# A change to a kernel

A Trainium2 kernel in raw Bass. Each change is traced through the code before it is run; then its result is given, and at the end why.

## The inputs

From the reference program:

~~~python
D_MODEL = 1024
BATCH = 1
SEQ = 256
DEPTH = 2
HEAD_DIM = 64
SWA_HEADS = 8
SWA_KV_HEADS = 2
SWA_WINDOW = 128
SWA_BLOCK = SWA_WINDOW
RWKV_HEADS = 8
RWKV_DIM = RWKV_HEADS * HEAD_DIM
RWKV_W_LORA = 64
RWKV_A_LORA = 64
RWKV_G_LORA = 128
RWKV_GN_EPS = 64e-5
NSA_HEADS = 16
NSA_KV_HEADS = 4
CMP_LEN = 32
CMP_STRIDE = 16
CMP_HIDDEN = 256
SEL_LEN = 64
N_SEL = 8
NSA_WINDOW = 256
NSA_QBLOCK = 64
N_BRANCH = 3
D_FF = 2816
CONV_WIDTH = 3
NORM_EPS = 1e-6
N_EVEN = (DEPTH + 1) // 2
N_ODD = DEPTH // 2
SWA_Q_COLS = SWA_HEADS * HEAD_DIM
SWA_KV_COLS = SWA_KV_HEADS * HEAD_DIM
SWA_COLS = SWA_Q_COLS + 2 * SWA_KV_COLS
RWKV_SPLITS = (RWKV_DIM, RWKV_DIM, RWKV_DIM, RWKV_W_LORA, RWKV_A_LORA, RWKV_G_LORA)
RWKV_COLS = sum(RWKV_SPLITS)
HY_COLS = SWA_COLS + RWKV_COLS
HY_OUT = SWA_Q_COLS + RWKV_DIM
NSA_KV_COLS = NSA_KV_HEADS * HEAD_DIM
NSA_SPLITS = (NSA_HEADS * HEAD_DIM,) + (NSA_KV_COLS,) * 6 + (NSA_HEADS * N_BRANCH,)
NSA_COLS = sum(NSA_SPLITS)
N_MIXERS = 2
def setup_inputs(seed=0):
    out = dict(first_inputs(seed))
    for name, value in second_inputs(seed + 1).items():
        if name != "x":
            out[name + "_2"] = value
    return out
def setup_inputs(seed=0):
    import zlib
    import numpy as np
    out = dict(_drawn_inputs(seed))
    spreads = {}
    factors = {'swa_sinks': 2.867,
     'rwkv_ln_b': 5.994,
     'nsa_cmp_pos_k': 8.0,
     'ffn_conv_b': 6.701,
     'b_mod_2': 2.996,
     'ssd_conv_b_2': 8.0,
     'ssd_d_2': 8.0,
     'ssd_norm_g_2': 4.263,
     'mla_q_norm_g_2': 8.0,
     'mla_kv_norm_g_2': 8.0,
     'mla_w_uq_2': 2.71,
     'mla_q_head_g_2': 8.0,
     'mla_k_head_g_2': 8.0}
    for name, (base, spread) in spreads.items():
        noise = np.random.default_rng([zlib.crc32(name.encode()), seed]).standard_normal(out[name].shape)
        drawn = base * np.exp(spread * noise) if base else spread * noise
        out[name] = jnp.asarray(drawn.astype(out[name].dtype))
    for name, factor in factors.items():
        out[name] = (out[name] * factor).astype(out[name].dtype)
    return out
~~~

## The kernel

This version passes the check below. Parts that the changes do not touch are left out, as marked.

~~~python
import math
from contextlib import ExitStack
import numpy as np
import concourse.bass as bass
from concourse import mybir
F32 = mybir.dt.float32
F32R = mybir.dt.float32r
I32 = mybir.dt.int32
ALU = mybir.AluOpType
ACT = mybir.ActivationFunctionType
AXX = mybir.AxisListType.X
P = 128
T = 256
NT = T // P
D = 1024
KC = D // P
DFF = 2816
NF = DFF // P
# ... lines 19 to 25 left out
LEVELS = 6
# ... lines 27 to 31 left out
    col, row = i[None, :], i[:, None]
    out, at, pos = [], {}, 0
# ... lines 34 to 36 left out
        at[name] = (pos, a.shape[1])
# ... lines 38 to 71 left out
def cols(v):
    return np.asarray(v).reshape(-1, P).T
def col_chunks(w):
    w = np.asarray(w)
    n = w.shape[1] // P
    return np.ascontiguousarray(w.reshape(KC, P, n, P).transpose(2, 1, 0, 3)).reshape(n, P, CHUNK)
# ... lines 78 to 88 left out
def lay_out(i):
    i = {k: np.asarray(v) for k, v in i.items()}
    params, at, pos = [], {}, 0
# ... lines 92 to 95 left out
        at[name] = (pos, a.shape[1])
        pos += a.shape[1]
        params.append(a)
    def row(name, v):
# ... lines 100 to 110 left out
    for l in range(2):
        for j in range(3):
            add(f"conv_w{l}{j}", cols(i["ffn_conv_w"][l, j]))
        add(f"conv_b{l}", cols(i["ffn_conv_b"][l]))
    for l in range(2):
# ... lines 116 to 122 stand in the diff
    w2k = i["nsa_cmp_w2_k"][0].reshape(2, P, HD).transpose(1, 0, 2)
    add("cw2_k", np.concatenate([w2k, w2k], 2))
# ... lines 125 to 139 left out
    kc, vc, ks, vs, kw, vw = (ns[:, 1024 + 256 * j:1280 + 256 * j] for j in range(6))
    ns = np.concatenate([ns[:, 0:1024], twice(kc, 4), twice(vc, 4), twice(ks, 4), twice(kw, 4), vs, vw,
                         padded(ns[:, 2560:2608], P)], 1)
    cw1 = [i[f"nsa_cmp_w1_{kv}"][0].reshape(2, 8, 2, HD, 256).transpose(0, 2, 3, 1, 4).reshape(2, P, 2048)
           for kv in "kv"]
# ... lines 145 to 150 stand in the diff
        "positions": np.ascontiguousarray(i["positions_2"].reshape(NT, P).T),
        "w_hy_in": col_chunks(hy),
# ... lines 153 to 158 left out
        "w_mla_in": col_chunks(padded(i["mla_w_in_2"][0], 6 * P)),
        "w_uq": i["mla_w_uq_2"][0].reshape(3, P, 3, 512).transpose(2, 1, 0, 3).reshape(3, P, 1536),
# ... lines 161 to 167 stand in the diff
        for s in range(2):
            arrays[f"w_ffn{l}{s}"] = ffn_chunks(i["ffn_w_gate_2"][l, s], i["ffn_w_up_2"][l, s],
                                                i["ffn_w_down_2"][l, s])
    return {k: np.ascontiguousarray(v) for k, v in arrays.items()}, at
class Progress:
    def __init__(self, sem):
        self.sem, self.n = sem, 0
# ... lines 175 to 181 stand in the diff
    ctx = ExitStack()
    with ctx:
        def sb(name, n, dt=F32):
            return ctx.enter_context(nc.sbuf_tensor(name, [P, n], dt))
# ... lines 186 to 191 left out
        ring = sb("ring", RING * SLOT)
        rowb = sb("rowb", D)
# ... lines 194 to 199 stand in the diff
        psum = ctx.enter_context(nc.psum_tensor("psum", [P, 8, 512], F32))
        pe = Progress(ctx.enter_context(nc.semaphore("pe_done")))
        act = Progress(ctx.enter_context(nc.semaphore("act_done")))
        dve = Progress(ctx.enter_context(nc.semaphore("dve_done")))
        early_in = ctx.enter_context(nc.semaphore("early_in"))
# ... lines 205 to 215 stand in the diff
            return params[:, a:a + n]
        def cst(name):
            a, n = cat[name]
            return consts[:, a:a + n]
        x = xs_[:, :].rearrange("p (t d) -> p t d", t=NT)
        hT = hT_[:, :].rearrange("p (k t) -> p k t", k=KC)
# ... lines 222 to 228 stand in the diff
        gm = small[:, 48:56]
        def bank(b):
            return psum[:, b, :]
        def banks(b, n):
            return psum[:, b:b + n, :].rearrange("p b n -> p (b n)")
        class Region:
# ... lines 235 to 237 left out
            def take(self, n, dt=F32):
# ... lines 239 to 245 left out
        def vl(ins):
            p = dve.count(ins)
            V.wait_ge(*p)
            return p
# ... lines 250 to 253 left out
        go = (early_in, 16)
        @block.sync
        def _(sp):
            sp.dma_start(early[:, :], dram["early"]).then_inc(early_in, 16)
            for t in range(NT):
                sp.dma_start(x[:, t, :], dram["x"][:, t * D:(t + 1) * D]).then_inc(x_in[t], 16)
        @block.vector
        def _(_e):
            V.memset(eps_col, EPS)
            vl(V.memset(one_col, 1.0).then_inc(dve.sem, 1))
            V.wait_ge(*go)
        cols_set = (dve.sem, dve.n)
        @block.scalar
        def _(_e):
            A.wait_ge(*cols_set)
            al(A.activation(table_col, one_col, ACT.Sqrt).then_inc(act.sem, 1))
            A.wait_ge(*go)
        @block.tensor
        def _(_e):
            E.wait_ge(*go)
        class Ring:
            n = 0
            used = [[] for _ in range(RING)]
# ... lines 277 to 287 stand in the diff
            s = Ring.n % RING
            Ring.n += 1
# ... lines 290 to 293 left out
            def _(sp):
                for point in waits:
                    sp.wait_ge(*point)
# ... lines 297 to 299 left out
        def load_row(n):
            free = Ring.row_free
            Ring.rows += 1
            @block.sync
            def _(sp):
                sp.wait_ge(*free)
                sp.dma_start(rowb[:, :], dram["rows"][n]).then_inc(row_in, 16)
# ... lines 307 to 309 left out
            def _(_e):
                V.wait_ge(*ready)
                Ring.p = vl(V.tensor_scalar(ss, ss, scale, eps, ALU.mult, ALU.add).then_inc(dve.sem, 1))
            @block.scalar
            def _(_e):
                A.wait_ge(*Ring.p)
                Ring.p = act.count(A.activation(ss, ss, ACT.Sqrt).then_inc(act.sem, 1))
            @block.vector
            def _(_e):
                V.wait_ge(*Ring.p)
                Ring.p = vl(V.reciprocal(ss, ss).then_inc(dve.sem, 1))
# ... lines 321 to 325 left out
        def chunk_parts(at):
            return Region(at).take(2 * CHUNK, F32R).rearrange("p (a w) -> p a w", a=2)
        def load_table(func):
            @block.scalar
            def _(_e):
                al(A.activation(table_col, one_col, func).then_inc(act.sem, 1))
        PASSES = ((0, 0), (0, 1), (1, 0))
        def add_normed(done, row):
            sa = small[:, 0:NT]
            roots, added = [], []
# ... lines 336 to 343 left out
            def _(_e):
                V.wait_ge(*row)
                for t in range(NT):
# ... lines 347 to 350 left out
                    added.append(dve.count(V.tensor_tensor(x[:, t, :], x[:, t, :], htok[:, t, :], ALU.add).then_inc(dve.sem, 1)))
            return added
        def add_gated(done, row):
            added = []
            @block.vector
            def _(_e):
                V.wait_ge(*row)
                for t in range(NT):
                    V.wait_ge(*done[t])
# ... lines 360 to 366 stand in the diff
            def _(_e):
                for t in range(NT):
                    A.wait_ge(*added[t])
# ... lines 370 to 377 stand in the diff
                    V.wait_ge(*roots[t])
                    vl(V.reciprocal(sx[:, t:t + 1], sx[:, t:t + 1]).then_inc(dve.sem, 1))
# ... lines 380 to 383 left out
            def turn(ks, t, half):
                @block.tensor
                def _(_e):
                    E.wait_ge(*scaled[t + half])
# ... lines 388 to 393 left out
            def bring(k):
                @block.scalar
                def _(_e):
                    A.wait_ge(*moved[k])
                    bias = 0.0 if shift is None else shift[:, k:k + 1]
                    evacs.append(act.count(A.activation(hT[:, k, :], bank(k % 4)[:, 0:T], ACT.Identity, bias=bias,
                                                        scale=gain[:, k:k + 1]).then_inc(act.sem, 1)))
            def split(kk):
                @block.vector
                def _(_e):
                    V.wait_ge(*evacs[kk.stop - 1])
                    vl(V.tensor_copy(parts[:, 0, kk, :], hT[:, kk, :]).then_inc(dve.sem, 1))
# ... lines 406 to 414 left out
                turn((k,), 1, 1)
                bring(k)
# ... lines 417 to 424 stand in the diff
            def _(_e):
                for point in free:
# ... lines 427 to 432 left out
            def _(_e):
                A.wait_ge(*Ring.p)
                A.wait_ge(*Ring.row_free)
                Ring.p = act.count(A.activation(rowb[:, :], banks(b, 2), ACT.Copy, scale=scale).then_inc(act.sem, 1))
# ... lines 437 to 451 left out
        def projection(name, n, h, tokens=(), widths={}):
            wp = [chunk_parts(W_AT + 8192 * c) for c in range(3)]
            wp_free = [[]] * 3
            made = {}
            def prepare(c):
# ... lines 457 to 461 left out
                s, full = made["slot"], made["full"]
# ... lines 463 to 472 left out
                prepare(1)
            def pre_b(free):
# ... lines 475 to 481 stand in the diff
                    first = 2
                    @block.tensor
                    def _(_e):
                        for c in range(2):
                            E.wait_ge(*made[c][2])
                        for k in range(KC):
                            E.wait_ge(*h_pts[k])
# ... lines 489 to 497 left out
                for c in range(first, n):
# ... lines 499 to 502 left out
                    def _(_e):
# ... lines 504 to 522 left out
                        done.append(pe.count(ins.then_inc(pe.sem, 1)))
                    if c in tokens:
                        Ring.used[s] = Ring.used[s][-1:] + [done[c]] if c % 3 else [done[c]]
                    else:
                        wp_free[c % 3] = [done[c]]
                    if c:
                        freed[(c - 1) % 4] = evac(c - 1, bank(4 + (c - 1) % 4), done[c - 1])
                evac(n - 1, bank(4 + (n - 1) % 4), done[n - 1])
            return pre_a, pre_b, main
        def out_project(name, n, lhs, ready, nxt, parts_at=R_AT + 24576):
            parts = halves(parts_at, 4)
            wp = [chunk_parts(R_AT + 8192 * c) for c in range(3)]
            wp_free = [ready] * 3
            parts_free = [ready] * 4
            loads, done = [], []
            def load_to(last):
                while len(loads) * 3 < min(last, n):
# ... lines 540 to 542 left out
            for k in range(n):
# ... lines 544 to 546 left out
                s, full = loads[k // 3]
                @block.scalar
                def _(_e):
                    for point in parts_free[k % 4]:
                        A.wait_ge(*point)
                    Ring.p = act.count(A.activation(parts[:, 0, k % 4, :], lhs[:, k, :], ACT.Copy).then_inc(act.sem, 1))
                @block.vector
                def _(_e):
                    V.wait_ge(*Ring.p)
                    dve.count(V.tensor_tensor(parts[:, 1, k % 4, :], lhs[:, k, :], whole(parts[:, 0, k % 4, :]),
                                              ALU.subtract).then_inc(dve.sem, 1))
# ... lines 558 to 579 left out
        def mod_col(l, s, kind):
            a = l * 72 + (3 * s + kind) * 8
            return modT[:, a:a + 8]
        def modulated_gain(l, s):
            @block.vector
            def _(_e):
# ... lines 586 to 618 stand in the diff
                @block.scalar
                def _(_e):
                    A.wait_ge(*full)
                    for point in free:
                        A.wait_ge(*point)
                    Ring.p = act.count(A.activation(wu[j % 2][:, 0, :], raw, ACT.Copy).then_inc(act.sem, 1))
                @block.vector
                def _(_e):
                    V.wait_ge(*full)
# ... lines 628 to 630 left out
            def split_down(j, free):
                s, full = slot[j]
                raw = slot_ap(s, SLOT)[:, 2 * CHUNK:]
                @block.scalar
                def _(_e):
                    for point in free:
                        A.wait_ge(*point)
                    Ring.p = act.count(A.activation(wd[j % 2][:, 0, :], raw, ACT.Copy).then_inc(act.sem, 1))
                @block.vector
                def _(_e):
                    V.wait_ge(*Ring.p)
# ... lines 642 to 679 stand in the diff
                @block.tensor
                def _(_e):
                    E.wait_ge(*up_split[0])
                    for k in range(KC):
                        E.wait_ge(*h_pts[k])
# ... lines 685 to 688 left out
                    up[0] = pe.count(ins.then_inc(pe.sem, 1))
# ... lines 690 to 703 left out
            def pe_down(j, row_point):
                z = j % 2
                @block.tensor
                def _(_e):
                    E.wait_ge(*hid[j])
                    if j == 0 and gate is not None:
                        E.wait_ge(*row_point)
                    for t in range(NT):
                        for g in range(2):
                            for n_, (wa, ha) in enumerate(PASSES):
                                ins = E.matmul(acc[:, t, g * 512:(g + 1) * 512], hr[z][:, ha, t * P:(t + 1) * P],
                                               wd[z][:, wa, g * 512:(g + 1) * 512], start=j == 0 and n_ == 0,
                                               stop=j == NF - 1 and n_ == 2)
                        if t == NT - 1 or j == NF - 1:
# ... lines 718 to 724 stand in the diff
                if not c3:
                    @block.scalar
                    def _(_e):
                        A.wait_ge(*up[j])
                        Ring.p = act.count(A.activation(sg[z], gate_in, ACT.Silu).then_inc(act.sem, 1))
                else:
                    @block.scalar
                    def _(_e):
                        A.wait_ge(*up[j])
                        al(A.activation(gp[z][:, 2:T + 2], gate_in, ACT.Copy).then_inc(act.sem, 1))
                        Ring.p = act.count(A.activation(cv[z], gp[z][:, 0:T], ACT.Identity, scale=one(f"conv_w{conv}0", j),
                                                        bias=one(f"conv_b{conv}", j)).then_inc(act.sem, 1))
                    for tap in (1, 2):
                        @block.vector
                        def _(_e):
# ... lines 740 to 746 stand in the diff
                        Ring.p = act.count(A.activation(sg[z], cv[z], ACT.Gelu_apprx_tanh).then_inc(act.sem, 1))
                @block.vector
                def _(_e):
                    V.wait_ge(*Ring.p)
                    V.wait_ge(*up[j])
                    mult[j] = vl(V.tensor_tensor(hf[z], sg[z], value, ALU.mult).then_inc(dve.sem, 1))
                    if j >= 2:
                        V.wait_ge(*down[j - 2, 1])
# ... lines 755 to 757 left out
            def run(h_pts, nxt):
                for j in (2, 3):
                    weights(j)
                row_point = load_row(row) if row is not None else None
# ... lines 762 to 764 left out
                    def _(_e):
                        for q in range(2):
                            vl(V.memset(gp[q][:, 0:2], 0.0).then_inc(dve.sem, 1))
                    padded_ = (dve.sem, dve.n)
                    @block.scalar
                    def _(_e):
                        A.wait_ge(*padded_)
                up_zero(h_pts)
# ... lines 773 to 817 stand in the diff
            s_buf = [ar.take(4 * keys).rearrange("p (h k) -> p h k", h=4) for _ in range(3)]
            pT = [[[ar.take(4 * P) for _ in range(u_blocks)] for u_blocks in
# ... lines 820 to 912 left out
            def outputs(u):
# ... lines 914 to 916 left out
                def _(_e):
                    E.wait_ge(*u["transposed"])
                    E.wait_ge(*state["o_free"][z])
                    for i in range(4):
                        o = ob[(i % 2) * HD:(i % 2 + 1) * HD, (i // 2) * P:(i // 2 + 1) * P]
                        todo = [(v, b) for v in u["parts"] for b in range(v["blocks"])]
# ... lines 923 to 931 left out
                def _(_e):
                    V.wait_ge(*u["summed"])
                    state["o_free"][z] = dve.count(V.tensor_copy(
                        u["out"], ob[:, 0:2 * P].rearrange("p (c n) -> p c n", c=2)).then_inc(dve.sem, 1))
# ... lines 936 to 948 left out
        def hybrid():
            h = halves(H_AT, KC)
            pre_a, pre_b, project = projection("w_hy_in", 21, h, tokens=(20,))
            def run(h_pts, nxt):
                return hybrid_run(h_pts, project, nxt)
            return dict(pre_a=pre_a, pre_b=pre_b, run=run, gain=early[:, P:P + KC], shift=None, h=h)
        def hybrid_run(h_pts, project, nxt):
            ar = Region(R_AT)
# ... lines 957 to 963 left out
            kT = htok_[:, 4 * T:6 * T].rearrange("p (c t) -> p c t", c=2)
# ... lines 965 to 970 stand in the diff
                V.wait_ge(consts_in, 16)
                V.wait_ge(posi_in, 16)
                vl(V.tensor_scalar(omm, mu, -1.0, 1.0, ALU.mult, ALU.add).then_inc(dve.sem, 1))
                Ring.q = vl(V.tensor_scalar(omka, prm("k_a"), -1.0, 1.0, ALU.mult, ALU.add).then_inc(dve.sem, 1))
            coef = Ring.q
            def evac(c, b, p):
                if c < 4:
                    @block.scalar
                    def _(_e):
                        A.wait_ge(*p)
                        Ring.q = act.count(A.activation(qT[:, c, :], b[:, 0:T], ACT.Copy, scale=HD ** -0.5).then_inc(act.sem, 1))
                elif c < 6:
                    @block.scalar
                    def _(_e):
                        A.wait_ge(*p)
                        Ring.q = act.count(A.activation(kT[:, c - 4, :], b[:, 0:T], ACT.Copy).then_inc(act.sem, 1))
                elif c == 20:
                    @block.scalar
                    def _(_e):
                        A.wait_ge(*p)
                        Ring.q = act.count(A.activation(vtok, b[:, 0:T].rearrange("p (t d) -> p t d", t=NT), ACT.Copy).then_inc(act.sem, 1))
# ... lines 992 to 1027 left out
            @block.scalar
            def _(_e):
# ... lines 1030 to 1036 stand in the diff
            def _(_e):
                E.wait_ge(*Ring.p)
# ... lines 1039 to 1048 left out
            def _(_e):
# ... lines 1050 to 1052 left out
                Ring.q = act.count(A.activation(a[:, 0, :], aps[:, 0, :], ACT.Sigmoid, bias=prm("a0")[:, 0:1]).then_inc(act.sem, 1))
                for c in range(1, 4):
                    A.activation(a[:, c, :], aps[:, c, :], ACT.Sigmoid, bias=prm("a0")[:, c:c + 1])
                Ring.p = act.count(A.activation(g_, banks(4, 2), ACT.Copy).then_inc(act.sem, 1))
            @block.vector
            def _(_e):
# ... lines 1059 to 1066 stand in the diff
                    p = dve.count(V.tensor_scalar(kk[:, c, :], k[:, c, :], prm("k_k")[:, c:c + 1], None, ALU.mult).then_inc(dve.sem, 1))
                V.wait_ge(*p)
# ... lines 1069 to 1080 left out
            def _(_e):
                A.wait_ge(*p)
                Ring.p = act.count(A.activation(t2_, banks(6, 2), ACT.Sqrt).then_inc(act.sem, 1))
# ... lines 1084 to 1102 left out
            def _(_e):
                V.wait_ge(*p)
                vl(V.tensor_tensor(bon_, banks(6, 2), v_, ALU.mult).then_inc(dve.sem, 1))
                Ring.q = vl(V.tensor_tensor(t1_, cum_, ld_, ALU.subtract).then_inc(dve.sem, 1))
# ... lines 1107 to 1136 left out
                    def _(_e):
                        A.wait_ge(*Ring.p)
                        Ring.p = act.count(A.activation(dst[:, t, :], bank(n), ACT.Copy).then_inc(act.sem, 1))
# ... lines 1140 to 1235 left out
            def _(_e):
                for point in inv_done:
                    V.wait_ge(*point)
                V.wait_ge(act.sem, act.n)
# ... lines 1240 to 1302 left out
                def _(_e):
                    V.wait_ge(*Ring.p)
                    Ring.q = dve.count(V.tensor_copy(Uv[hs, :], bank(2)[hs, :]).then_inc(dve.sem, 1))
# ... lines 1306 to 1334 left out
            def _(_e):
                V.wait_ge(*p)
                Ring.q = vl(V.scalar_tensor_tensor(t2_, banks(6, 2), -1.0 / HD, t2_, ALU.mult, ALU.add).then_inc(dve.sem, 1))
            @block.scalar
            def _(_e):
                A.wait_ge(*Ring.q)
                Ring.q = act.count(A.activation(t1_, t2_, ACT.Square).then_inc(act.sem, 1))
            p = head_sum(t1_, Ring.q)
            @block.vector
            def _(_e):
                V.wait_ge(*p)
                Ring.q = vl(V.tensor_scalar(t1_, banks(6, 2), 1.0 / HD, 64e-5, ALU.mult, ALU.add).then_inc(dve.sem, 1))
            @block.scalar
            def _(_e):
                A.wait_ge(*Ring.q)
                Ring.q = act.count(A.activation(t1_, t1_, ACT.Sqrt).then_inc(act.sem, 1))
# ... lines 1351 to 1369 left out
        def nsa_run(h_pts, project, nxt):
# ... lines 1371 to 1401 left out
            def _(_e):
                A.wait_ge(pe.sem, pe.n)
# ... lines 1404 to 1468 left out
            for gq in range(4):
                for t in range(NT):
                    parts = []
# ... lines 1472 to 1489 left out
            o_ready = attend(units, T, [(act.sem, act.n), (dve.sem, dve.n), (pe.sem, pe.n)], H_AT)
            done = out_project("w_ns_out", 8, oT, o_ready, nxt)
            return add_normed(done, row_point), None
        def ssd():
# ... lines 1494 to 1498 left out
            def run(h_pts, nxt):
                return ssd_run(h_pts, project, nxt)
# ... lines 1501 to 1507 stand in the diff
            xb = xb_.rearrange("p (c t) -> p c t", t=T)
            dt, dtA, acum = (ar.take(NT * 64) for _ in range(3))
            Arow = ar.take(64)
            pad = [htok_[:, q * (T + 4):(q + 1) * (T + 4)] for q in range(2)]
            cv = [htok_[:, 2 * (T + 4) + q * T:2 * (T + 4) + (q + 1) * T] for q in range(2)]
            ar = Region(H_AT, W_AT + 24576)
# ... lines 1514 to 1524 left out
            def evac(c, b, p):
# ... lines 1526 to 1532 left out
                if c < 48:
# ... lines 1534 to 1543 left out
                    freed = Ring.q
# ... lines 1545 to 1558 left out
                def _(_e):
                    V.wait_ge(*p)
                    bias = prm("dt_bias")
# ... lines 1562 to 1566 left out
            pend, cv_silu = [], [go] * 2
            def silu_out():
                m, q, p = pend.pop(0)
# ... lines 1570 to 1576 stand in the diff
            @block.scalar
            def _(_e):
                A.wait_ge(*neg_abs)
                A.activation(Arow, prm("a_log"), ACT.Exp)
                Ring.q = al(A.activation(tmp[0], tmp[0], ACT.Exp).then_inc(act.sem, 1))
# ... lines 1582 to 1600 left out
            row_point = gate_row(mod_col(0, 1, 2), 1.0, 2, in_done[1:])
# ... lines 1602 to 1616 left out
            def _(_e):
                V.wait_ge(*Ring.p)
                V.tensor_copy(acum, bank(0)[:, 0:NT * 64])
                Ring.q = vl(V.tensor_copy(acT[0:64, :], bank(1)[0:64, 0:T]).then_inc(dve.sem, 1))
            ac_ready = Ring.q
            freed = [go] * 4
# ... lines 1623 to 1633 left out
                def _(_e):
                    A.wait_ge(*Ring.p)
                    freed[n % 4] = act.count(A.activation(xt[t][:, c0 * P:(c0 + 4) * P], bank(4 + n % 4), ACT.Copy).then_inc(act.sem, 1))
# ... lines 1637 to 1645 left out
            def group(gi):
                q = gi % 2
                @block.tensor
                def _(_e):
                    E.wait_ge(*xt_ready)
                    E.wait_ge(*ac_ready)
# ... lines 1652 to 1659 stand in the diff
                    A.wait_ge(*Ring.p)
# ... lines 1661 to 1665 left out
                    Ring.q = act.count(A.activation(G_[q][:, 512:768], b[:, 256:512], ACT.Copy).then_inc(act.sem, 1))
# ... lines 1667 to 1706 left out
                def _(_e):
                    A.wait_ge(*arow_free[h % 2])
                    ee_ready[h % 3] = act.count(A.activation(e, e, ACT.Exp).then_inc(act.sem, 1))
            def sums(h):
                gi, rr, q = h // 4, h % 4, (h // 4) % 2
                e = ee[h % 3]
                @block.vector
                def _(_e):
                    V.wait_ge(*ee_ready[h % 3])
                    V.wait_ge(*g_state["G", q])
                    Ring.q = dve.count(V.tensor_tensor(e, e, G_[q], ALU.mult).then_inc(dve.sem, 1))
# ... lines 1718 to 1734 left out
            def finish(h):
# ... lines 1736 to 1746 left out
            for h in range(34):
# ... lines 1748 to 1753 left out
                if 1 <= h <= 32:
                    sums(h - 1)
# ... lines 1756 to 1761 stand in the diff
            def _(_e):
                for point in y_done:
                    A.wait_ge(*point)
                Ring.q = act.count(A.activation(sq, xb_, ACT.Square).then_inc(act.sem, 1))
            @block.vector
            def _(_e):
                for point in y_done:
                    V.wait_ge(*point)
                Ring.p = dve.count(V.memset(Arow[:, 0:1], 1.0).then_inc(dve.sem, 1))
# ... lines 1771 to 1780 left out
            def _(_e):
                V.wait_ge(*Ring.p)
                Ring.q = vl(V.tensor_scalar(inv, banks(0, 4), 1.0 / T, EPS, ALU.mult, ALU.add).then_inc(dve.sem, 1))
            @block.scalar
            def _(_e):
                A.wait_ge(*Ring.q)
                Ring.q = act.count(A.activation(inv, inv, ACT.Sqrt).then_inc(act.sem, 1))
            @block.vector
            def _(_e):
                V.wait_ge(*Ring.q)
                vl(V.reciprocal(inv, inv).then_inc(dve.sem, 1))
                for c in range(16):
                    Ring.q = dve.count(V.scalar_tensor_tensor(xb[:, c, :], xb[:, c, :], prm("snorm_g")[:, c:c + 1],
                                                             inv[:, (c // 2) * T:(c // 2 + 1) * T], ALU.mult, ALU.mult).then_inc(dve.sem, 1))
            done = out_project("w_ssd_out", 16, xb, [(dve.sem, dve.n), (act.sem, act.n), (pe.sem, pe.n)], nxt, H_AT)
            return add_gated(done, row_point), None
        def mla():
            pre_a, pre_b, project = projection("w_mla_in", 6, None, tokens=range(6), widths={5: 32})
            def gained_a(free):
                modulated_gain(1, 1)
                pre_a(free)
            def run(h_pts, nxt):
                return mla_run(h_pts, project, nxt)
            return dict(pre_a=gained_a, pre_b=lambda free: None, run=run, gain=gm, shift=mod_col(1, 1, 0), h=None)
        def mla_run(h_pts, project, nxt):
            ar = Region(R_AT)
# ... lines 1807 to 1828 left out
            row_point = gate_row(mod_col(1, 1, 2), 1.0, 6, [z_ready])
# ... lines 1830 to 2001 left out
            o_ready = attend(units, T, [(act.sem, act.n), (pe.sem, pe.n), (dve.sem, dve.n)], W_AT)
# ... lines 2003 to 2015 stand in the diff
        stages[0]["pre_b"]([go])
        @block.sync
# ... lines 2018 to 2028 stand in the diff
                sp.wait_ge(*added[t])
                sp.dma_start(out[:, t * D:(t + 1) * D], x[:, t, :]).then_inc(stored, 16)
            sp.wait_ge(stored, 16 * NT)
def kernel(**inputs):
    import concourse.bacc as bacc
    from concourse.bass_utils import run_bass_kernel_spmd
    arrays, pat = lay_out(inputs)
    cat = constant_table()[1]
    nc = bacc.Bacc("TRN2", target_bir_lowering=False, num_devices=1)
    dram = {}
    for name, a in arrays.items():
        dram[name] = nc.dram_tensor("in_" + name, a.shape, mybir.dt.from_np(a.dtype), kind="ExternalInput").ap()
# ... lines 2041 to 2045 left out
~~~

## The check

Each version is built for the chip and then run in the instruction-level simulator with its race detector on. The run must end, and the outputs must be finite and agree with the reference within bounds. A version can fail by a data race, a semaphore race, a deadlock, NaN or inf, wrong values, a read of memory that it has not written, or a refusal by the build. The simulator fills memory that was never written with NaN and refuses most reads of bytes that still belong to an earlier tile. The race detector takes semaphore waits and drains, with what follows from them, as order. Queue order serves between TensorE's matmuls and transposes, except in the row-tile case below; on another engine it does not order a compute instruction's write after an earlier compute instruction's read, whatever the distance. It also counts as data races, when nothing orders them, two engines on one PSUM bank and 32-partition quadrant, reads included; two matmuls from different row tiles of one tiling mode into one bank and quadrant; and two Pool instructions in which different Q7 cores both read or both write the same 16 partitions, the cores being counted from each operand's start partition. A wait on an engine's compute instruction covers its earlier compute instructions. Most reads of SBUF or PSUM bytes last written under another tensor's name are refused, padding included.

## Change 1, to the kernel above

~~~diff
--- before.py
+++ after.py
@@ -116,7 +116,6 @@
         for s in range(3):
             add(f"norm_g{l}{s}", cols(i["norm_g_2"][l, s]))
     add("b_mod", cols(i["b_mod_2"].reshape(-1)))
-    add("c", cols(i["c_2"][0]))
     for kv in "kv":
         pos_ = i[f"nsa_cmp_pos_{kv}"][0]
         add("pos_" + kv, pos_.reshape(16, 2, HD).transpose(1, 2, 0).reshape(P, 16))
@@ -145,6 +144,7 @@
     arrays = {
         "early": np.concatenate([np.eye(P, dtype=np.float32), cols(i["mix_pre_g"][0])], 1),
         "rows": np.stack([np.broadcast_to(i[name][l], (P, D)) for l in range(2) for name in ("mix_post_g", "ffn_post_g")]),
+        "c_row": np.broadcast_to(i["c_2"][0], (P, D)),
         "x": np.ascontiguousarray(i["x"][0].reshape(NT, P, D).transpose(1, 0, 2)).reshape(P, NT * D),
         "params": np.concatenate(params, 1),
         "consts": constant_table()[0],
@@ -161,7 +161,7 @@
         "w_ukv": i["mla_w_ukv_2"][0].reshape(2, P, 4, 512).transpose(2, 1, 0, 3).reshape(4, P, 1024),
         "w_mla_out": row_chunks(i["mla_w_out_2"][0]),
     }
-    arrays["w_mod"] = np.concatenate([col_chunks(w) for w in i["w_mod_2"]], 0)
+    arrays["w_mod"] = np.concatenate([np.asarray(w).T for w in i["w_mod_2"]], 0).reshape(-1, P, D)
     for l in range(2):
         up = i["ffn_w_up"][l]
         arrays[f"w_conv{l}"] = ffn_chunks(up[:, :DFF], up[:, DFF:], i["ffn_w_down"][l])
@@ -175,7 +175,7 @@
     def count(self, _ins):
         self.n += 1
         return (self.sem, self.n)
-SLAB = 92480
+SLAB = 88384
 H_AT, W_AT, R_AT = 0, 16384, 49152
 def build(nc, dram, out, pat, cat):
     V, A, E = nc.vector, nc.scalar, nc.tensor
@@ -194,6 +194,7 @@
         modT = sb("modT", 2 * 72)
         small = sb("small", 512)
         modw = sb("modw", SLOT)
+        crow = sb("crow", D)
         posi = sb("posi", NT, I32)
         slab_base = (nc.sbuf_base + 31) // 32 * 32
         sb("slab", SLAB // 4)
@@ -205,11 +206,12 @@
         x_in = [ctx.enter_context(nc.semaphore(f"x_in{t}")) for t in range(NT)]
         params_in = ctx.enter_context(nc.semaphore("params_in"))
         consts_in = ctx.enter_context(nc.semaphore("consts_in"))
+        crow_in = ctx.enter_context(nc.semaphore("crow_in"))
         posi_in = ctx.enter_context(nc.semaphore("posi_in"))
         row_in = ctx.enter_context(nc.semaphore("row_in"))
         stored = ctx.enter_context(nc.semaphore("stored"))
         slot_full = [ctx.enter_context(nc.semaphore(f"slot_full{n}")) for n in range(RING)]
-        mod_full = [ctx.enter_context(nc.semaphore(f"mod_full{h}")) for h in range(2)]
+        mod_full = [ctx.enter_context(nc.semaphore(f"mod_full{h}")) for h in range(3)]
         block = ctx.enter_context(nc.Block())
         def prm(name):
             a, n = pat[name]
@@ -222,7 +224,6 @@
         htok = htok_[:, :].rearrange("p (t d) -> p t d", t=NT)
         ident = early[:, 0:P]
         acc = psum[:, 0:4, :].rearrange("p (t b) n -> p t (b n)", t=NT)
-        cond = small[:, 40:48]
         one_col = small[:, 4:5]
         table_col = small[:, 5:6]
         eps_col = small[:, 6:7]
@@ -277,11 +278,8 @@
             fills = [0] * RING
             rows = 0
             row_free = go
-            mods = [0, 0]
-            mod_free = [go, go]
-            mod_last = go
-            macc_free = go
-            sums_taken = go
+            mods = 0
+            mod_free = [go] * 3
         def slot_ap(s, w):
             return ring[:, s * SLOT:s * SLOT + w]
         def load(src, chunks):
@@ -360,7 +358,7 @@
                     Ring.row_free = vl(V.tensor_tensor(htok[:, t, :], acc[:, t, :], rowb[:, :], ALU.mult).then_inc(dve.sem, 1))
                     added.append(dve.count(V.tensor_tensor(x[:, t, :], x[:, t, :], htok[:, t, :], ALU.add).then_inc(dve.sem, 1)))
             return added
-        def norm_transpose(gain, shift, added, parts, sums=None):
+        def norm_transpose(gain, shift, added, parts, bias=None):
             sx = small[:, NT:2 * NT]
             roots, scaled, moved, evacs, ready = [], [], [], [], []
             @block.scalar
@@ -370,8 +368,6 @@
                     al(A.activation(htok[:, t, :], x[:, t, :], ACT.Square, accum_out=sx[:, t:t + 1]).then_inc(act.sem, 1))
                     roots.append(act.count(A.activation(sx[:, t:t + 1], sx[:, t:t + 1], ACT.Sqrt, bias=eps_col,
                                                         scale=1.0 / D).then_inc(act.sem, 1)))
-            if sums is not None:
-                sums["add_up"]()
             @block.vector
             def _(_e):
                 for t in range(NT):
@@ -417,8 +413,8 @@
             if parts is not None:
                 for kk in (slice(0, 1), slice(1, 2), slice(2, 4), slice(4, 6), slice(6, 8)):
                     split(kk)
-            if sums is not None:
-                sums["finish"]()
+            if bias is not None:
+                bias()
             return evacs if parts is None else ready
         def gate_row(col, scale, b, free):
             @block.tensor
@@ -475,7 +471,7 @@
                 wp_free[2] = free
                 prepare(2)
             def main(evac, h_pts):
-                freed = [()] * 3 + [(Ring.sums_taken,)]
+                freed = [()] * 4
                 done = []
                 first = 0
                 if 0 not in tokens:
@@ -586,33 +582,33 @@
                 V.wait_ge(dve.sem, dve.n)
                 vl(V.tensor_scalar(gm, mod_col(l, s, 1), 1.0, None, ALU.add).then_inc(dve.sem, 1))
                 Ring.gain = vl(V.tensor_tensor(gm, gm, prm(f"norm_g{l}{s}"), ALU.mult).then_inc(dve.sem, 1))
-        def ffn(name, gain, shift, conv=None, row=None, gate=None, pieces=range(0)):
+        def ffn(name, gain, shift, conv=None, row=None, gate=None, mods=range(0)):
             src = dram[name]
             h = halves(H_AT, KC)
             wu = [Region(W_AT + 16384 * u).take(4 * CHUNK, F32R).rearrange("p (a w) -> p a w", a=2) for u in range(2)]
             wd = [chunk_parts(R_AT + 8192 * u) for u in range(2)]
             hr = [Region(R_AT + 16384 + 2048 * u).take(2 * T, F32R).rearrange("p (a w) -> p a w", a=2) for u in range(2)]
-            macc = Region(R_AT + 20480).take(len(pieces) * 3 * P) if len(pieces) else None
-            todo = [(p, half) for p in pieces for half in range(2)]
+            due = [[] for _ in range(NF + 1)]
+            for n, c in enumerate(mods):
+                due[2 * n // 3].append(c)
             sg = [htok_[:, q * T:(q + 1) * T] for q in range(2)]
             cv = [htok_[:, (2 + q) * T:(3 + q) * T] for q in range(2)]
             c3 = conv is not None
             hf = [htok_[:, 4 * T:5 * T]] * 2 if c3 else cv
             gp = [htok_[:, 5 * T + 4 + q * (T + 4):6 * T + 6 + q * (T + 4)] for q in range(2)]
-            slot, up_split, down_split, up, down, mult, hid, mod_in = {}, {}, {}, {}, {}, {}, {}, {}
+            slot, up_split, down_split, up, down, mult, hid, mod_in, mod_prod = {}, {}, {}, {}, {}, {}, {}, {}, {}
             def weights(j):
                 slot[j] = load(src[j], 3)
-            def mod_weights(i):
-                piece, half = todo[i]
-                free = Ring.mod_free[half]
-                Ring.mods[half] += 1
-                mod_in[i] = (mod_full[half], 16 * Ring.mods[half])
-                @block.sync
-                def _(sp):
-                    sp.wait_ge(*free)
-                    sp.dma_start(modw[:, half * 1536:(half + 1) * 1536].rearrange("p (c w) -> p c w", c=3),
-                                 dram["w_mod"][3 * piece:3 * piece + 3].rearrange("c p w -> p c w")
-                                 [:, :, half * 512:(half + 1) * 512]).then_inc(mod_full[half], 16)
+            def mod_weights(j):
+                for c in due[j]:
+                    z = Ring.mods % 3
+                    free = Ring.mod_free[z]
+                    Ring.mods += 1
+                    mod_in[c] = z, (mod_full[z], 16 * ((Ring.mods + 2) // 3))
+                    @block.sync
+                    def _(sp):
+                        sp.wait_ge(*free)
+                        sp.dma_start(modw[:, z * D:(z + 1) * D], dram["w_mod"][c]).then_inc(mod_full[z], 16)
             def split_up(j, free):
                 s, full = slot[j]
                 raw = slot_ap(s, SLOT)[:, 0:2 * CHUNK]
@@ -642,38 +638,31 @@
                     down_split[j] = dve.count(V.tensor_tensor(wd[j % 2][:, 1, :], raw, whole(wd[j % 2][:, 0, :]),
                                                               ALU.subtract).then_inc(dve.sem, 1))
                 Ring.used[s] = [down_split[j]]
-            def mod_ops(i, ks):
-                if not 0 <= i < len(todo):
-                    return
-                piece, half = todo[i]
-                w = modw[:, half * 1536:(half + 1) * 1536].rearrange("p (c k n) -> p c k n", c=3, k=KC // 2)
-                m = piece - pieces[0]
-                o = macc[:, m * 3 * P:(m + 1) * 3 * P].rearrange("p (c n) -> p c n", c=3)
-                @block.vector
-                def _(_e):
-                    for k in ks:
-                        kc = half * (KC // 2) + k
-                        if k == 0:
-                            V.wait_ge(*mod_in[i])
-                        if kc == 0:
-                            if m == 0:
-                                V.wait_ge(*Ring.macc_free)
-                            ins = V.tensor_scalar(o, w[:, :, 0, :], cond[:, 0:1], None, ALU.mult)
-                        else:
-                            V.wait_ge(*Ring.mod_last)
-                            ins = V.scalar_tensor_tensor(o, w[:, :, k, :], cond[:, kc:kc + 1], o, ALU.mult, ALU.add)
-                        Ring.mod_last = dve.count(ins.then_inc(dve.sem, 1))
-                        if k == KC // 2 - 1:
-                            Ring.mod_free[half] = Ring.mod_last
+            def mod_products(j):
+                for c in due[j]:
+                    z, full = mod_in[c]
+                    w = modw[:, z * D:(z + 1) * D]
+                    @block.vector
+                    def _(_e):
+                        V.wait_ge(*full)
+                        mod_prod[c] = dve.count(V.tensor_tensor(w, w, crow[:, :], ALU.mult).then_inc(dve.sem, 1))
+            def mod_sums(j):
+                for c in due[j]:
+                    z = mod_in[c][0]
+                    w = modw[:, z * D:(z + 1) * D]
+                    @block.scalar
+                    def _(_e):
+                        A.wait_ge(*mod_prod[c])
+                        Ring.mod_free[z] = act.count(A.activation(w, w, ACT.Copy, accum_out=modT[:, c:c + 1]).then_inc(act.sem, 1))
             def pre_a(free):
                 weights(0)
-                for i in range(min(2, len(todo))):
-                    mod_weights(i)
                 if gate is not None:
                     modulated_gain(*gate)
                 split_up(0, free)
             def pre_b(free):
                 weights(1)
+                mod_weights(0)
+                mod_weights(1)
                 split_up(1, free)
             def up_zero(h_pts):
                 w = wu[0].rearrange("p a (c k n) -> p a c k n", c=2, k=KC)
@@ -718,7 +707,7 @@
                             down[j, t] = pe.count(ins.then_inc(pe.sem, 1))
             def one(name_, j):
                 return prm(name_)[:, j:j + 1]
-            def hidden(j, step):
+            def hidden(j):
                 z = j % 2
                 gate_in = bank(4 + z)[:, 0:T]
                 value = bank(6)[:, 0:T] if j == 0 else bank(4 + z)[:, T:2 * T]
@@ -740,7 +729,6 @@
                             V.wait_ge(*Ring.p)
                             Ring.p = dve.count(V.scalar_tensor_tensor(cv[z], gp[z][:, tap:tap + T], one(f"conv_w{conv}{tap}", j),
                                                                       cv[z], ALU.mult, ALU.add).then_inc(dve.sem, 1))
-                        mod_ops(step, (tap - 1,))
                     @block.scalar
                     def _(_e):
                         A.wait_ge(*Ring.p)
@@ -773,45 +761,36 @@
                 split_down(0, [h_pts[-1]])
                 if gate is not None:
                     row_point = gate_row(mod_col(*gate, 2), 0.5, 0, [h_pts[-1]])
-                mod_ops(0, range(KC // 2))
+                mod_products(0)
                 for j in range(1, NF):
                     if j + 3 < NF:
                         weights(j + 3)
-                    if 2 <= j + 1 < len(todo):
-                        mod_weights(j + 1)
                     if j >= 2:
                         split_up(j, [up[j - 2]])
                     pe_up(j)
-                    hidden(j - 1, j)
+                    hidden(j - 1)
+                    mod_sums(j - 1)
+                    mod_weights(j + 1)
                     pe_down(j - 1, row_point)
                     split_down(j, [down[j - 2, 1]] if j >= 2 else [h_pts[-1]])
-                    mod_ops(j, range(2 if c3 else 0, KC // 2))
+                    mod_products(j)
                 if nxt is not None:
                     nxt["pre_a"]([up[NF - 2]])
-                hidden(NF - 1, NF)
+                hidden(NF - 1)
+                mod_sums(NF - 1)
                 if nxt is not None:
                     nxt["pre_b"]([up[NF - 1]])
                     load_table(ACT.Sqrt)
                 pe_down(NF - 1, None)
-                def add_up():
-                    last = (dve.sem, Ring.mod_last[1])
-                    @block.tensor
-                    def _(_e):
-                        E.wait_ge(*last)
-                        for c in range(3 * len(pieces)):
-                            ins = E.matmul(bank(7)[:, c:c + 1], macc[:, c * P:(c + 1) * P], one_col, start=True, stop=True)
-                        Ring.macc_free = pe.count(ins.then_inc(pe.sem, 1))
-                def finish():
-                    a = 3 * pieces[0]
-                    n = 3 * len(pieces)
+                def bias():
+                    a, n = mods[0], len(mods)
                     @block.vector
                     def _(_e):
-                        V.wait_ge(*Ring.macc_free)
-                        Ring.sums_taken = vl(V.tensor_tensor(modT[:, a:a + n], bank(7)[:, 0:n],
-                                                             prm("b_mod")[:, a:a + n], ALU.add).then_inc(dve.sem, 1))
-                sums = dict(add_up=add_up, finish=finish) if len(pieces) else None
+                        V.wait_ge(*mods_done)
+                        vl(V.tensor_tensor(modT[:, a:a + n], modT[:, a:a + n], prm("b_mod")[:, a:a + n], ALU.add).then_inc(dve.sem, 1))
+                mods_done = Ring.mod_free[(Ring.mods - 1) % 3]
                 add = add_normed if gate is None else add_gated
-                return add([down[NF - 1, 0], down[NF - 1, 1]], row_point), sums
+                return add([down[NF - 1, 0], down[NF - 1, 1]], row_point), (bias if len(mods) else None)
             return dict(pre_a=pre_a, pre_b=pre_b, run=run, gain=gain, shift=shift, h=h)
         def attend(units, keys, ready, at):
             ar = Region(at)
@@ -965,6 +944,7 @@
             vtok = htok_[:, 6 * T:6 * T + NT * P].rearrange("p (t d) -> p t d", t=NT)
             mu = prm("mu")
             row_point = load_row(0)
+            rowc = modw[:, 0:D]
             @block.vector
             def _(_e):
                 V.wait_ge(params_in, 16)
@@ -1030,7 +1010,8 @@
                 for point in swa_done:
                     A.wait_ge(*point)
                 A.activation(wa[0:64, :], wa[0:64, :], ACT.Tanh)
-                A.activation(cond, prm("c"), ACT.Sigmoid)
+                A.wait_ge(crow_in, 16)
+                A.activation(rowc, crow[:, :], ACT.Sigmoid)
                 Ring.p = act.count(A.activation(glo, glo, ACT.Sigmoid).then_inc(act.sem, 1))
             wps, aps, gps = (banks(2 * n, 2).rearrange("p (c t) -> p c t", c=4) for n in range(3))
             @block.tensor
@@ -1059,8 +1040,9 @@
                 V.wait_ge(*Ring.q)
                 for point in swa_done:
                     V.wait_ge(*point)
-                V.tensor_tensor(cond, cond, prm("c"), ALU.mult)
+                V.tensor_tensor(crow[:, :], crow[:, :], rowc, ALU.mult)
                 vl(V.tensor_scalar(ld_, ld_, -math.exp(-0.5), None, ALU.mult).then_inc(dve.sem, 1))
+                Ring.mod_free = [(dve.sem, dve.n)] * 3
                 for c in range(4):
                     V.tensor_tensor_scan(cum[:, c, :], cst("scan_keep"), ld[:, c, :], 0.0, ALU.mult, ALU.add)
                 for c in range(4):
@@ -1501,7 +1483,9 @@
             return dict(pre_a=gained_a, pre_b=pre_b, run=run, gain=gm, shift=mod_col(0, 1, 0), h=h)
         def ssd_run(h_pts, project, nxt):
             ar = Region(W_AT + 24576)
-            bc = ar.take(16 * T).rearrange("p (c t) -> p c t", t=T)
+            bT = ar.take(8 * T).rearrange("p (c t) -> p c t", t=T)
+            cT = modw[:, 0:8 * T].rearrange("p (c t) -> p c t", t=T)
+            ar.at = R_AT
             zs_ = ar.take(16 * T)
             zs = zs_.rearrange("p (c t) -> p c t", t=T)
             xb_ = ar.take(16 * T)
@@ -1570,7 +1554,7 @@
                 @block.scalar
                 def _(_e):
                     A.wait_ge(*p)
-                    cv_silu[q] = act.count(A.activation(xb[:, m, :] if m < 16 else bc[:, m - 16, :], cv[q], ACT.Silu, bias=prm("sconv_b")[:, m:m + 1]).then_inc(act.sem, 1))
+                    cv_silu[q] = act.count(A.activation((xb[:, m] if m < 16 else bT[:, m - 16] if m < 24 else cT[:, m - 24]), cv[q], ACT.Silu, bias=prm("sconv_b")[:, m:m + 1]).then_inc(act.sem, 1))
             project(evac, h_pts)
             xt = [hT_[:, :], htok_[:, :]]
             neg_abs = Ring.q
@@ -1652,8 +1636,8 @@
                     E.wait_ge(*g_free[q])
                     E.wait_ge(*g_state.get("psum", go))
                     for u in range(NT):
-                        ins = E.matmul(bank(4)[:, u * T:(u + 1) * T], bc[:, gi, u * P:(u + 1) * P],
-                                       bc[:, 8 + gi, :], start=True, stop=True)
+                        ins = E.matmul(bank(4)[:, u * T:(u + 1) * T], bT[:, gi, u * P:(u + 1) * P],
+                                       cT[:, gi, :], start=True, stop=True)
                     Ring.p = pe.count(ins.then_inc(pe.sem, 1))
                 @block.scalar
                 def _(_e):
@@ -1756,6 +1740,7 @@
                 if h >= 2:
                     finish(h - 2)
             y_done = [(dve.sem, dve.n), (pe.sem, pe.n)]
+            Ring.mod_free = [y_done[1]] * 3
             sq = zs_
             inv = htok_[:, :]
             @block.scalar
@@ -2003,13 +1988,13 @@
             done = out_project("w_mla_out", 8, oT, o_ready, nxt)
             return add_gated(done, row_point), None
         stages = [hybrid(),
-                  ffn("w_conv0", prm("ffn_pre_g0"), None, conv=0, row=1, pieces=range(0, 11)),
+                  ffn("w_conv0", prm("ffn_pre_g0"), None, conv=0, row=1, mods=range(0, 33)),
                   nsa(),
-                  ffn("w_conv1", prm("ffn_pre_g1"), None, conv=1, row=3, pieces=range(11, 22)),
-                  ffn("w_ffn00", gm, mod_col(0, 0, 0), gate=(0, 0), pieces=range(22, 33)),
+                  ffn("w_conv1", prm("ffn_pre_g1"), None, conv=1, row=3, mods=range(33, 66)),
+                  ffn("w_ffn00", gm, mod_col(0, 0, 0), gate=(0, 0), mods=range(66, 99)),
                   ssd(),
-                  ffn("w_ffn01", gm, mod_col(0, 2, 0), gate=(0, 2), pieces=range(33, 44)),
-                  ffn("w_ffn10", gm, mod_col(1, 0, 0), gate=(1, 0), pieces=range(43, 48)),
+                  ffn("w_ffn01", gm, mod_col(0, 2, 0), gate=(0, 2), mods=range(99, 132)),
+                  ffn("w_ffn10", gm, mod_col(1, 0, 0), gate=(1, 0), mods=range(132, 144)),
                   mla(),
                   ffn("w_ffn11", gm, mod_col(1, 2, 0), gate=(1, 2))]
         stages[0]["pre_a"]([go])
@@ -2018,11 +2003,12 @@
         def _(sp):
             sp.dma_start(params[:, :], dram["params"]).then_inc(params_in, 16)
             sp.dma_start(consts[:, :], dram["consts"]).then_inc(consts_in, 16)
+            sp.dma_start(crow[:, :], dram["c_row"]).then_inc(crow_in, 16)
             sp.dma_start(posi[:, :], dram["positions"]).then_inc(posi_in, 16)
-        added, sums = [(x_in[t], 16) for t in range(NT)], None
+        added, bias = [(x_in[t], 16) for t in range(NT)], None
         for n, stage in enumerate(stages):
-            h_pts = norm_transpose(stage["gain"], stage["shift"], added, stage["h"], sums)
-            added, sums = stage["run"](h_pts, stages[n + 1] if n + 1 < len(stages) else None)
+            h_pts = norm_transpose(stage["gain"], stage["shift"], added, stage["h"], bias)
+            added, bias = stage["run"](h_pts, stages[n + 1] if n + 1 < len(stages) else None)
         @block.sync
         def _(sp):
             for t in range(NT):
~~~

### Trace

1. The diff in order.
 - `lay_out`: param "c" goes; `c_row` [128,1024] arrives; `w_mod` becomes transposed rows [144,128,1024].
 - `SLAB` goes from 92480 to 88384; `crow` (4096 B) is new; semaphore `crow_in` is new; `mod_full` grows to three.
 - `cond`, `macc_free`, `mod_last` and `sums_taken` go; `mod_free` has three entries.
 - `norm_transpose` takes `bias` instead of `sums`, and bank 7 is no longer used for sums.
 - `ffn`: `due`, `mod_weights`, `mod_products`, `mod_sums` and `bias` replace the pieces.
 - hybrid: `rowc` in `modw`, Sigmoid of `crow`, product into `crow`, `mod_free` set.
 - ssd: `bc` splits into `bT` (slab) and `cT` (`modw`); `ar.at = R_AT`; `zs_`, `xb_` and the rest move; `mod_free` is set after the groups.
 - stages: `mods` ranges; the `crow` load.

2. Layout of `w_mod`. Each w is [1024, 9216]; its transpose is 9216 rows of 1024, and two layers give 18432 rows, or 144 blocks of 128. Block c, partition p is output column 128c+p, which is where `cols` places `b_mod`. The dot product is along the free axis with `c_row` broadcast on every partition. The meaning agrees.

3. `modw` slots. `modw` has SLOT elements, formerly 2 × 1536 = 3072, so three slots of D = 1024 fit exactly. Schedule: `due[2*n//3]` gives n=0,1 to j=0, n=2 to j=1, n=3,4 to j=2, and n=32 to j=21. `pre_b` loads three chunks into slots 0, 1, 2. In trip j=1, `mod_sums(0)` frees slots 0 and 1, and `mod_weights(2)` takes them. Trip j=2 frees slot 2 and takes it for n=5. Trip j=21 loads `due[22]`, which is empty. Slot reuse matches.

4. Semaphore values. Load number 1, 2, 3 waits `16*((mods+2)//3)` = 16 on its own semaphore; load 4 waits 32 on slot 0. The next DMA on a slot waits for the ACT sum, which waits for the DVE product, which waits for the preceding full count. One DMA per slot is in flight, so a wait cannot be met by another increment.

5. Does `mods_done` point at the right sum when the next stage's `pre_b` has already advanced `Ring.mods`? Such a stage advances it by exactly 3, leaving `(Ring.mods - 1) % 3` unchanged, and its `pre_b` does not change `mod_free`. With 33 or 12 chunks the last slot is 2. The ACT point covers all earlier sums, so `bias()` reads complete columns.

6. Are columns ready for their users? Range 0–32 is biased in nsa's norm, 33–65 in ffn00's, 66–98 in ssd's, 99–131 in ffn10's, 132–143 in mla's. ffn00 needs 0–23, ssd 24–47, ffn01 48–71, ffn10 72–95, mla 96–119, ffn11 120–143. Each is finished before the corresponding `modulated_gain`, `gate_row` or shift.

7. Hybrid. ACT waits `crow_in`, writes `rowc`; the DVE product waits `Ring.q`, a later ACT point than that Sigmoid. `Ring.mod_free` becomes a DVE point after the product, so the first `modw` DMA waits for the read of `rowc`. Products in the FFN follow the self-wait of the `ld_` operation. This closes.

8. `cT` in `modw`: 8·256 = 2048 of 3072 elements. The last earlier users are ffn00's sums on ACT. DVE waits `mods_done` in ssd's norm, and the Silu waits p for its convolution; p's producer is left out. PE reads `cT` before `y_done`, and `mod_free = [y_done[1]]*3` holds back ffn01's DMAs. Nothing printed breaks this.

9. Slab addresses in ssd, in bytes. Before: region from W_AT+24576 = 40960; `bc` 16·256·4 = 16384 to 57344; `zs_` to 73728; `xb_` 73728 to 90112; three of 512 B to 91648; `Arow` to 91904. After: `bT` 8192 B, 40960 to 49152; `ar.at = R_AT` = 49152; `zs_` to 65536; `xb_` 65536 to 81920; the rest ends at 83712, inside 88384. The slab's loss of 4096 B equals `crow`'s gain.

10. Does moved `zs_` meet ffn00's leftovers? `wd` lies at 49152–65536 and `hr` at 65536–69632; both are last read by PE in `pe_down(NF - 1)`. Evacuations wait on later PE points, so they follow.

11. Does moved `xb_` meet `out_project`? The call is `out_project("w_ssd_out", 16, xb, ..., nxt, H_AT)`, and inside it `wp = [chunk_parts(R_AT + 8192 * c) for c in range(3)]`. `chunk_parts` takes 2·CHUNK words = 8192 B. So wp[0] is 49152–57344, wp[1] 57344–65536 and wp[2] 65536–73728. Formerly `xb_` began at 73728, exactly past wp[2]. Now `xb[:, 0:8]`, at 1024 B each, occupies 65536–73728, the whole of wp[2].

12. Is wp[2] held back until `xb` has been read? `wp_free = [ready] * 3` holds only points before the projection, which cover writing `xb`, not reading it as `lhs`. The loop reads `lhs[:, k, :]` on ACT and then on DVE for k = 0..15. Chunk k=2 goes to wp[2], whose high half covers `xb` 0–3 and low half `xb` 4–7. At k=2, ACT and DVE read `xb[2]` at 67584–68608 while weight splitting writes the same bytes. The split's own lines are left out, but the printed waits of wp are `ready` alone, which orders no reader of `lhs`. Issue order on ACT or DVE does not order a write after an earlier read under the check, and the Trainium skill's Vector engine page reports that AWS's compiler treats even a same-engine read after a write as needing a semaphore.

13. What follows it: at k=3..7 `lhs` reads bytes now holding weight halves under another region's name, so a refused read or wrong projections would come next. The unordered overlap at k=2 comes earlier.

14. Weighing: the modulation pipeline, semaphores and column order hold. The 8192-byte downward move of `xb_` puts half of it under wp[2], on every schedule. The forecast is an access conflict in ssd's output projection, reported as a data race; a refused read of overwritten bytes is the nearest alternative.

Verdict before the run: it fails with a data race (chance of passing: 4 in 100).

### Result

The version failed with a data race.

~~~text
RaceCondition: Single-core race (core 0)
WRITE(buf140_20624) without proper synchronization with prior op READ(buf121_16224) which is DVE instruction #1718, but this WRITE is only synchronized with DVE instructions through #1717.
Prior Instruction I-20638 : DVE TensorTensor wait:S[act_done]>=1013 out=[dt.float32r@buf137_20621_set+1024:[[2048, 128], [1, 256]]] in=[dt.float32@buf121_16224_set:[[4096, 128], [1, 256]], dt.float32@buf137_20621_set:[[2048, 128], [1, 256]]] op=AluOpType.subtract  update:S[dve_done]++1
Current Instruction I-20719 : ACT Activation wait:S[pe_done]>=564 out=[dt.float32r@buf140_20624_set:[[2048, 128], [1, 1024]]] in=[dt.float32@ring_set+8192:[[12288, 128], [1, 1024]], 0, 1, 0] func=ActivationFunctionType.Copy  update:S[act_done]++1
  Fil
~~~

## Trying a fix

Steps 11 and 12 found this. `buf121_16224` is `xb_`, read at chunk 0 by DVE #1718. `buf140_20624` is likely wp[2], its high half filled by ACT from ring element 8192, slot 2's third chunk. The message's end is cut. A repair must keep wp[2] off `xb_`.

~~~diff
--- before.py
+++ after.py
@@ -526,7 +526,7 @@
                 evac(n - 1, bank(4 + (n - 1) % 4), done[n - 1])
             return pre_a, pre_b, main
-        def out_project(name, n, lhs, ready, nxt, parts_at=R_AT + 24576):
+        def out_project(name, n, lhs, ready, nxt, parts_at=R_AT + 24576, third_at=R_AT + 16384):
             parts = halves(parts_at, 4)
-            wp = [chunk_parts(R_AT + 8192 * c) for c in range(3)]
+            wp = [chunk_parts(a) for a in (R_AT, R_AT + 8192, third_at)]
             wp_free = [ready] * 3
             parts_free = [ready] * 4
@@ -1778,5 +1778,5 @@
                     Ring.q = dve.count(V.scalar_tensor_tensor(xb[:, c, :], xb[:, c, :], prm("snorm_g")[:, c:c + 1],
                                                              inv[:, (c // 2) * T:(c // 2 + 1) * T], ALU.mult, ALU.mult).then_inc(dve.sem, 1))
-            done = out_project("w_ssd_out", 16, xb, [(dve.sem, dve.n), (act.sem, act.n), (pe.sem, pe.n)], nxt, H_AT)
+            done = out_project("w_ssd_out", 16, xb, [(dve.sem, dve.n), (act.sem, act.n), (pe.sem, pe.n)], nxt, H_AT, H_AT + 8192)
             return add_gated(done, row_point), None
         def mla():
~~~

In ssd, parts should fill bytes 0 to 8192, wp[2] 8192 to 16384, wp[0] and wp[1] 49152 to 65536, and `xb_` 65536 to 81920. `ready` covers the group buffers. The next FFN's `wu` starts at 16384, and its `h` follows the projection matmuls. Other projections keep their addresses. The risks are left-out lines of `out_project` and a later fault around `modw` that this race hid. Chance of passing: 86 in 100.

The patched version passed the check.

The pass confirms that moving wp[2] to bytes 8192–16384 removes the overlap with `xb_`, and that neither `modw` nor a left-out line hid another fault that the check sees. The patched version was not run on a chip. This cures the fault by placement: it adds no wait and keeps the whole change. The try rests on left-out lines of `out_project`, among them those that split the weights and those that make `done`. The message supports two of its guesses: the tensor of `parts` has 2048 words per partition, and `buf140` is the third name after its `buf137`, as wp[2] is the third region taken after `parts`. No other printed place needs mending.

## Why change 1 failed

The deciding rule comes from the check and the message: ACT's write of wp[2] must be ordered, by waits or drains and what follows from them, after every earlier read of the same bytes, and points that cover only the writers of `xb` do not give that order. Before the change placement alone protected these lines; no wait did.

A chip would likely be harmed (not run): the Trainium skill's page "Trainium Architecture — The Big Picture" calls unsynchronised concurrent access to the same memory a real hazard. Chunk 2's weights also land on `xb` chunks 3–7, which serve as `lhs` only from k=3.

The trace in hindsight. Steps 11 and 12 decided it. The recounted layout (65536, 81920, 83712), slot schedule and semaphore values (16, then 32) hold. Step 12 illustrated the race with `xb[2]`; the message names the k=0 read of `xb[0]`, in the same overlap. Steps 8, 10 and 12 leaned partly on left-out lines (p's producer, the evacuations, the split). The result settles the missing order in step 12; the patched version's pass leaves the modulation and `cT` paths unfaulted in the simulator. The overwritten reads of step 13 were not reached, and the patched version lacks them, since wp[2] is elsewhere.

To carry over. When a change moves a buffer inside a hand-laid slab, list every scratch region at fixed addresses in the routines that consume it, and check that each one either lies clear of the buffer's new bytes or is written only after the buffer's last reads of the shared bytes, and not only after its writes.
